# A change to a kernel

A Trainium2 kernel in Tile for eight cores. Each change is traced through the code before it is run; then its result is given, and at the end why.

## The inputs

From the reference program:

~~~python
D_MODEL = 2048
BATCH = 1
SEQ = 512
DEPTH = 1
HEAD_DIM = 64
N_HEADS_A = 16
N_HEADS_B = 16
N_KV_B = 2
REP_B = N_HEADS_B // N_KV_B
D_A = N_HEADS_A * HEAD_DIM
D_B = N_HEADS_B * HEAD_DIM
D_KV_B = N_KV_B * HEAD_DIM
D_MIX = D_A + D_B
IN_COLS = 3 * D_A + D_B + 2 * D_KV_B
N_ALIBI = N_HEADS_A + N_HEADS_B
DILATED_CFG = ((128, 1), (512, 4), (2048, 16))
SWA_WINDOW = 128
BLK = 128
D_FF = -(-(8 * D_MODEL) // (3 * 256)) * 256
EPS = 1e-6
kernel_name = "hybrid_dilated_swa_sink_alibi"
_drawn_inputs = setup_float32
def setup_float32(seed: int = 0) -> dict:
    key = jax.random.key(0)
    ks = jax.random.split(key, 12)
    f32 = jnp.float32
    x = jax.random.normal(ks[0], (BATCH, SEQ, D_MODEL), f32)
    attn_norm = 1.0 + 0.05 * jax.random.normal(ks[1], (DEPTH, D_MODEL), f32)
    w_in = jax.random.normal(ks[2], (DEPTH, D_MODEL, IN_COLS), f32) * D_MODEL ** -0.5
    sinks = 0.5 * jax.random.normal(ks[3], (DEPTH, N_HEADS_B), f32)
    out_norm_a = 1.0 + 0.05 * jax.random.normal(ks[4], (DEPTH, D_A), f32)
    out_norm_b = 1.0 + 0.05 * jax.random.normal(ks[5], (DEPTH, D_B), f32)
    w_out = jax.random.normal(ks[6], (DEPTH, D_MIX, D_MODEL), f32) * D_MIX ** -0.5
    ffn_norm = 1.0 + 0.05 * jax.random.normal(ks[7], (DEPTH, D_MODEL), f32)
    w_gate = jax.random.normal(ks[8], (DEPTH, D_MODEL, D_FF), f32) * D_MODEL ** -0.5
    w_up = jax.random.normal(ks[9], (DEPTH, D_MODEL, D_FF), f32) * D_MODEL ** -0.5
    w_down = jax.random.normal(ks[10], (DEPTH, D_FF, D_MODEL), f32) * D_FF ** -0.5
    final_norm = 1.0 + 0.05 * jax.random.normal(ks[11], (D_MODEL,), f32)
    return {"x": x, "attn_norm": attn_norm, "w_in": w_in, "sinks": sinks,
            "out_norm_a": out_norm_a, "out_norm_b": out_norm_b, "w_out": w_out,
            "ffn_norm": ffn_norm, "w_gate": w_gate, "w_up": w_up, "w_down": w_down,
            "final_norm": final_norm}
def setup_float32(seed=0):
    import zlib
    import numpy as np
    out = dict(_drawn_inputs(seed))
    spreads = {}
    factors = {}
    for name, (base, spread) in spreads.items():
        noise = np.random.default_rng([zlib.crc32(name.encode()), seed]).standard_normal(out[name].shape)
        drawn = base * np.exp(spread * noise) if base else spread * noise
        out[name] = __import__('jax').numpy.asarray(drawn.astype(out[name].dtype))
    for name, factor in factors.items():
        out[name] = (out[name] * factor).astype(out[name].dtype)
    return out
def setup_inputs():
    return {k: jnp.asarray(v).astype(jnp.bfloat16) for k, v in setup_float32(0).items()}
~~~

## The kernel

This version passes the check below.

~~~python
import contextlib
import numpy as np
from concourse import mybir
import concourse.bass as bass
from concourse.masks import make_identity
ALL = ("core_a", "core_b", "hbm")
BF = mybir.dt.bfloat16
F32 = mybir.dt.float32
ACT = mybir.ActivationFunctionType
ALU = mybir.AluOpType
AX = mybir.AxisListType
ET = mybir.EngineType
EPS = 1e-6
NEG = -1e30
D = 2048
def input_shard_spec():
    return {
        "sinks": (None, ALL),
        "out_norm_a": (None, ALL),
        "out_norm_b": (None, ALL),
        "w_out": (None, None, ALL),
        "ffn_norm": (None, ALL),
        "w_gate": (None, None, ALL),
        "w_up": (None, None, ALL),
        "w_down": (None, None, ALL),
        "final_norm": (ALL,),
    }
def tables():
    p = np.arange(128)[:, None]
    j = np.arange(512)[None, :]
    dist = 384 + p - j
    mult = ((dist <= 128).astype(np.float64) + (dist % 4 == 0) + (dist % 16 == 0)) * (dist >= 0)
    lnm = np.where(mult > 0, np.log(np.maximum(mult, 1e-9)), NEG).astype(np.float32)
    idx = np.arange(32, dtype=np.float64)
    s = np.exp2(-8.0 * (idx + 1.0) / 32)
    sa, sb = s[0::2], s[1::2]
    sl = np.stack([[-sa[2 * c], -sa[2 * c + 1], -sb[2 * c], -sb[2 * c + 1]] for c in range(8)])
    return lnm, np.broadcast_to(sl[:, None, :], (8, 128, 4)).astype(np.float32).copy()
def weave(dense, light):
    n, m = len(dense), len(light)
    i = 0
    for j, f in enumerate(light):
        f()
        upto = (j + 1) * n // m
        while i < upto:
            dense[i]()
            i += 1
    while i < n:
        dense[i]()
        i += 1
def kernel(tc, ins, outs):
    nc = tc.nc
    G = [list(range(8))]
    x = ins["x"][0]
    w_in = ins["w_in"][0]
    out = outs[0][0]
    lnm_np, sl_np = tables()
    lnm_d = nc.inline_tensor(lnm_np, name="lnm")
    sl_d = nc.inline_tensor(sl_np, name="slopes")
    def after(later, earlier):
        tc.add_manual_dep(later.ins, earlier.ins.name,
                          mybir.DependencyInfo(mybir.DependencyClass.Sync, mybir.DependencyReason.DATA), reason="order")
    with contextlib.ExitStack() as st:
        st.enter_context(tc.manual_schedule(engines={ET.PE, ET.DVE, ET.Activation, ET.Pool, ET.SP}))
        pool = st.enter_context(tc.sbuf_pool(name="sb", bufs=1))
        rot = st.enter_context(tc.sbuf_pool(name="rot", bufs=3))
        attn_cm = tc.sbuf_pool(name="attn", bufs=1, side="right")
        attn = attn_cm.__enter__()
        psum = st.enter_context(tc.psum_pool(name="ps", bufs=1))
        upl = st.enter_context(tc.sbuf_pool(name="upl", bufs=2))
        early_cm = tc.sbuf_pool(name="early", bufs=1)
        early = early_cm.__enter__()
        nbufs = {"mm": 3, "S": 2, "PT": 2, "po": 1}
        def bank(tag, shape, dt=F32):
            return psum.tile(shape, dt, tag=tag, name=tag, bufs=nbufs[tag])
        GX = pool.tile([128, 4, 8, 260], BF, name="GX")
        G2 = pool.tile([128, 4, 8, 258], BF, name="G2")
        AC = pool.tile([128, 2, 5, 8, 256], BF, name="AC")
        AR = pool.tile([128, 2, 4, 256], BF, name="AR")
        wd = pool.tile([128, 6, 8, 256], BF, name="wd")
        wdf = wd[:].rearrange("p j r f -> p (j r f)")
        acf = AC[:].rearrange("p h j r f -> p (h j r f)")
        xT = wdf[:, 0:8192].rearrange("p (k s) -> p k s", k=16)
        xs = [wdf[:, 8192:10240], wdf[:, 10240:12288], acf[:, 0:2048], acf[:, 2048:4096]]
        wkv = acf[:, 4096:8192].rearrange("p (k c) -> p k c", k=16)
        g2f = G2[:].rearrange("p t r f -> p (t r f)")
        X2 = GX[:].rearrange("p i r f -> p (i r f)")[:, 0:8256].rearrange("p (t r f) -> p t r f", t=4, r=8)
        cc = st.enter_context(
            tc.collective(replica_groups=G, shared_outs=[t[:] for t in (GX, G2, AC, AR)], sems=24)
        )
        sems = list(cc.sems)
        def bcast(dst, src, pattern, sizes=None):
            sem = sems.pop(0)
            inc = cc.remote_dma_broadcast_einops(dst.bitcast(F32), src.bitcast(F32), remote_sem=sem, repeat=pattern,
                                                 sizes=sizes)
            trig = cc.last_trigger
            cc.wait_inc(sem, inc, acquire=[dst])
            return trig
        xv = x.rearrange("(t p) d -> p t d", p=128)
        wA = [g2f[:, 4128 + 2048 * i:4128 + 2048 * i + 2048].rearrange("p (k c) -> p k c", k=16) for i in range(2)]
        wA.append(acf[:, 16896:18944].rearrange("p (k c) -> p k c", k=16))
        wA.append(acf[:, 10240:12288].rearrange("p (k c) -> p k c", k=16))
        wv = w_in.rearrange("(k p) c -> p k c", p=128)
        gains = early.tile([16, 128], BF, name="gains")
        gain2 = early.tile([4, 128], BF, name="gain2")
        aux = AR[:].rearrange("p h b f -> p (h b f)").bitcast(F32)
        lnm, dist = aux[:, 0:512], aux[:, 512:1024]
        slc = pool.tile([128, 4], F32, name="slc")
        snk = pool.tile([128, 2], BF, name="snk")
        def ld_x(t):
            nc.sync.dma_start(out=xs[t], in_=xv[:, t, :])
        def ld_wa(kc):
            for i in range(3):
                nc.sync.dma_start(out=wA[i][:, 4 * kc:4 * kc + 4, :],
                                  in_=wv[:, 4 * kc:4 * kc + 4, bass.ds(pid * 128 + 1024 * i, 128)])
        nc.scalar.dma_start(out=gains[0:16, :], in_=ins["attn_norm"][0].rearrange("(k p) -> k p", p=128))
        nc.scalar.dma_start(out=gain2[0:1, :], in_=ins["out_norm_a"][:, :])
        nc.scalar.dma_start(out=gain2[1:2, :], in_=ins["out_norm_b"][:, :])
        nc.scalar.dma_start(out=gain2[2:4, :], in_=ins["ffn_norm"][0].rearrange("(k p) -> k p", p=128))
        ld_x(0)
        ld_x(1)
        pid = nc.sync.partition_id()
        ld_wa(0)
        ld_wa(1)
        ld_wa(2)
        nc.sync.dma_start(out=lnm, in_=lnm_d[:, :])
        nc.sync.dma_start(out=slc[:], in_=sl_d[bass.ds(pid, 1), :, :].rearrange("o p f -> (o p) f"))
        nc.sync.dma_start(out=snk[:], in_=ins["sinks"][:, :].to_broadcast([128, 2]))
        ld_wa(3)
        for kc in range(2):
            nc.sync.dma_start(out=wkv[:, 8 * kc:8 * kc + 8, :], in_=wv[:, 8 * kc:8 * kc + 8, 4096:4352])
        for kc in range(2):
            nc.sync.dma_start(out=wA[3][:, 8 * kc:8 * kc + 8, :],
                              in_=wv[:, 8 * kc:8 * kc + 8, bass.ds(pid * 128 + 3072, 128)])
        ld_x(2)
        ld_x(3)
        wo = pool.tile([128, 16, 256], BF, name="wo")
        xo = pool.tile([128, 4, 256], BF, name="xo")
        gf = pool.tile([128, 256], BF, name="gf")
        def ld_wo(gate):
            for q in range(2):
                d = nc.sync.dma_start(out=wo[:, 8 * q:8 * q + 8, :],
                                      in_=ins["w_out"][0].rearrange("(k p) c -> p k c", p=128)[:, 8 * q:8 * q + 8, :])
                after(d, gate)
            nc.sync.dma_start(out=xo[:], in_=xv[:, :, bass.ds(pid * 256, 256)])
            nc.sync.dma_start(out=gf[:], in_=ins["final_norm"][:].rearrange("(o c) -> o c", o=1).to_broadcast([128, 256]))
        wgu = {}
        def load_up_block(b, p, gate, names=("w_gate", "w_up")):
            lo, hi = 256 * b, min(704, 256 * b + 256)
            for n in names:
                w = p.tile([128, 16, hi - lo], BF, name=f"{n}{b}", bufs=1)
                wgu[n, b] = w
                for q in range(2):
                    d = nc.sync.dma_start(out=w[:, 8 * q:8 * q + 8, :],
                                          in_=ins[n][0].rearrange("(k p) c -> p k c", p=128)[:, 8 * q:8 * q + 8, lo:hi])
                    if gate is not None:
                        after(d, gate)
        warm = pool.tile([128, 512], BF, name="warm")
        nc.vector.memset(warm[:], 0.5)
        idb = pool.tile([128, 128], BF, name="idb")
        make_identity(nc, idb[:])
        idf = pool.tile([128, 128], F32, name="idf")
        make_identity(nc, idf[:])
        onf = pool.tile([128, 128], F32, name="onf")
        nc.vector.memset(onf[:], 1.0)
        onb = pool.tile([128, 1], BF, name="onb")
        nc.vector.memset(onb[:], 1.0)
        mhalf = pool.tile([128, 4], F32, name="mhalf")
        nc.vector.memset(mhalf[:], -0.5)
        gc = pool.tile([128, 4], F32, name="gc")
        gcb = pool.tile([128, 16], BF, name="gcb")
        mhs = pool.tile([128, 1], F32, name="mhs")
        def rstd_from(dst, src, n):
            w = int(np.prod(dst.shape[1:]))
            nc.gpsimd.tensor_scalar(out=dst, in0=src, scalar1=1.0 / n, scalar2=EPS, op0=ALU.mult, op1=ALU.add)
            nc.gpsimd.tensor_tensor(out=dst, in0=dst, in1=mhalf[:, 0:w], op=ALU.pow)
        def bc_rows(dst, rstd, n):
            ps = bank("S", [128, 128 * n])
            for t in range(n):
                dg = rot.tile([128, 128], F32, name="dg")
                nc.vector.tensor_scalar(out=dg[:], in0=idf[:], scalar1=rstd[:, t:t + 1], scalar2=None, op0=ALU.mult)
                nc.tensor.matmul(ps[:, t * 128:(t + 1) * 128], onf[:], dg[:], start=True, stop=True)
            nc.scalar.copy(out=dst, in_=ps[:])
        nc.gpsimd.iota(dist, pattern=[[-1, 512]], base=384, channel_multiplier=1,
                       allow_small_or_imprecise_dtypes=True)
        mA = [attn.tile([128, 512], F32, name=f"mA{h}") for h in range(2)]
        mB = [attn.tile([128, 256], F32, name=f"mB{h}") for h in range(2)]
        nsk = pool.tile([128, 2], F32, name="nsk")
        LB0 = [attn.tile([128, 129], F32, name=f"LBz{h}") for h in range(2)]
        LB = [[attn.tile([128, 257], F32, name=f"LB{h}{i}") for i in range(2)] for h in range(2)]
        def biases():
            nc.vector.tensor_scalar(out=nsk[:], in0=snk[:], scalar1=-1.0, scalar2=None, op0=ALU.mult)
            for h in range(2):
                nc.vector.tensor_copy(out=LB0[h][:, 128:129], in_=nsk[:, h:h + 1])
                for i in range(2):
                    nc.vector.tensor_copy(out=LB[h][i][:, 256:257], in_=nsk[:, h:h + 1])
                nc.vector.scalar_tensor_tensor(out=mA[h][:], in0=dist, scalar=slc[:, h:h + 1], in1=lnm,
                                               op0=ALU.mult, op1=ALU.add)
                nc.gpsimd.tensor_scalar(out=mB[h][:], in0=dist[:, 256:512], scalar1=slc[:, 2 + h:3 + h], scalar2=None,
                                        op0=ALU.mult)
                nc.gpsimd.affine_select(out=mB[h][:], in_=mB[h][:], compare_op=ALU.is_ge, fill=NEG, base=128,
                                        pattern=[[-1, 256]], channel_multiplier=1)
                nc.gpsimd.affine_select(out=mB[h][:], in_=mB[h][:], compare_op=ALU.is_ge, fill=NEG, base=-1,
                                        pattern=[[1, 256]], channel_multiplier=-1)
        ssq = pool.tile([128, 4, 4], F32, name="ssq")
        rstd1 = pool.tile([128, 4], F32, name="rstd1")
        r1bc = attn.tile([128, 512], F32, name="r1bc")
        qT, kT, vA = [attn.tile([128, 512], BF, name=n) for n in ("qTa", "kTa", "vA")]
        qTb, kTb = [attn.tile([128, 512], BF, name=n) for n in ("qTb", "kTb")]
        vB = attn.tile([128, 256], BF, name="vB")
        acc = {}
        def x_tr(t, kh):
            def f():
                tp = bank("PT", [128, 8, 128], BF)
                for k in range(8):
                    nc.tensor.transpose(tp[:, k, :], xs[t][:, (8 * kh + k) * 128:(8 * kh + k + 1) * 128], idb[:])
                nc.vector.tensor_tensor(out=xT[:, 8 * kh:8 * kh + 8, t * 128:(t + 1) * 128], in0=tp[:],
                                        in1=gcb[:, 8 * kh:8 * kh + 8].unsqueeze(2).to_broadcast([128, 8, 128]),
                                        op=ALU.mult)
            return f
        def x_sq(t, q, n):
            w = D // n
            junk = acf[:, 14848:16896]
            nc.scalar.activation(out=junk[:, 0:w], in_=xs[t][:, q * w:(q + 1) * w], func=ACT.Square,
                                 accum_out=ssq[:, t, q:q + 1])
        def x_rstd(hf, n):
            ts = slice(2 * hf, 2 * hf + 2)
            if n == 1:
                rstd_from(rstd1[:, ts], ssq[:, ts, 0], D)
            else:
                nc.vector.reduce_sum(out=rstd1[:, ts], in_=ssq[:, ts, 0:n], axis=AX.X)
                rstd_from(rstd1[:, ts], rstd1[:, ts], D)
        def qkv_a(kc, hf):
            def f():
                if kc == 0:
                    acc["qk", hf] = bank("mm", [128, 2, 256])
                    acc["v", hf] = bank("mm", [128, 2, 128])
                qk, v = acc["qk", hf], acc["v", hf]
                for k in range(4 * kc, 4 * kc + 4):
                    r = xT[:, k, 256 * hf:256 * hf + 256]
                    nc.tensor.matmul(qk[:, 0, :], wA[0][:, k, :], r, start=k == 0, stop=k == 15, skip_group_check=True)
                    nc.tensor.matmul(qk[:, 1, :], wA[1][:, k, :], r, start=False, stop=k == 15, skip_group_check=True)
                    for t in range(2):
                        nc.tensor.matmul(v[:, t, :], xT[:, k, 256 * hf + t * 128:256 * hf + (t + 1) * 128],
                                         wA[2][:, k, :], start=(k == 0 and t == 0), stop=k == 15,
                                         skip_group_check=True)
                if kc == 3:
                    hs = slice(256 * hf, 256 * hf + 256)
                    nc.vector.scalar_tensor_tensor(out=qT[:, hs], in0=qk[:, 0, :], scalar=0.125, in1=r1bc[:, hs],
                                                   op0=ALU.mult, op1=ALU.mult)
                    nc.vector.tensor_tensor(out=kT[:, hs], in0=qk[:, 1, :], in1=r1bc[:, hs], op=ALU.mult)
                    for t in range(2):
                        nc.scalar.mul(vA[:, 256 * hf + t * 128:256 * hf + (t + 1) * 128], v[:, t, :],
                                      rstd1[:, 2 * hf + t:2 * hf + t + 1])
            return f
        wg = acf[:, 12288:14336].rearrange("p (k i c) -> p k i c", k=16, i=2)
        vTb = acf[:, 14336:14848]
        def kv_prep(kc):
            ks = slice(8 * kc, 8 * kc + 8)
            for i in range(2):
                nc.gpsimd.tensor_copy(out=wg[:, ks, i, :], in_=wkv[:, ks, bass.ds(grp * 64 + 128 * i, 64)])
        def kv(c, hf):
            def f():
                hs = slice(256 * hf, 256 * hf + 256)
                if c == 0:
                    acc["kv"] = bank("mm", [128, 256])
                p = acc["kv"]
                for k in range(8 * c, 8 * c + 8):
                    nc.tensor.matmul(p[:], wg[:, k, :, :].rearrange("p a b -> p (a b)"), xT[:, k, hs], start=k == 0,
                                     stop=k == 15)
                if c == 1:
                    nc.scalar.copy(out=vTb[64:128, hs], in_=p[64:128, :])
                    nc.vector.tensor_tensor(out=kTb[0:64, hs], in0=p[0:64, :], in1=r1bc[0:64, hs], op=ALU.mult)
                    nc.vector.tensor_copy(out=kTb[64:128, hs], in_=kTb[0:64, hs])
            return f
        def vb(hf):
            tp = bank("PT", [128, 2, 64], BF)
            for i in range(2):
                t = 2 * hf + i
                nc.tensor.transpose(tp[:, i, :], vTb[64:128, t * 128:(t + 1) * 128], idb[64:128, 64:128])
            for i in range(2):
                t = 2 * hf + i
                nc.scalar.mul(vB[:, t * 64:(t + 1) * 64], tp[:, i, :], rstd1[:, t:t + 1])
        def q_b(c, hf):
            def f():
                hs = slice(256 * hf, 256 * hf + 256)
                if c == 0:
                    acc["qb"] = bank("mm", [128, 256])
                for k in range(8 * c, 8 * c + 8):
                    nc.tensor.matmul(acc["qb"][:], wA[3][:, k, :], xT[:, k, hs], start=k == 0, stop=k == 15)
                if c == 1:
                    nc.vector.scalar_tensor_tensor(out=qTb[:, hs], in0=acc["qb"][:], scalar=0.125, in1=r1bc[:, hs],
                                                   op0=ALU.mult, op1=ALU.mult)
            return f
        trig = {}
        def attention(is_a, hf):
            q, k, v = (qT, kT, vA) if is_a else (qTb, kTb, vB)
            go, gcol = (0, 0) if is_a else (2, 1)
            st8 = {}
            def s1(t):
                def f():
                    k0 = 0 if is_a else max(0, t - 1)
                    nb = t + 1 - k0
                    nk = nb * 128
                    nm = rot.tile([128, 2], F32, name="nm", bufs=4)
                    ss = rot.tile([128, 2], F32, name="ss", bufs=4)
                    sps, Ls, Ps = [], [], []
                    for h in range(2):
                        hp = slice(64 * h, 64 * h + 64)
                        sp = bank("S", [128, 512])
                        nc.tensor.matmul(sp[:, 0:nk], q[hp, t * 128:(t + 1) * 128], k[hp, k0 * 128:k0 * 128 + nk],
                                         start=True, stop=True)
                        sps.append(sp)
                    for h in range(2):
                        if is_a:
                            L = attn.tile([128, 512], F32, name="L", bufs=3)
                            bias, init, ne = mA[h][:, 512 - nk:512], 3e38, nk
                        else:
                            L = LB0[h] if t == 0 else LB[h][t % 2]
                            bias, init, ne = mB[h][:, 256 - nk:256], nsk[:, h:h + 1], nk + 1
                        nc.vector.tensor_tensor_reduce(out=L[:, 0:nk], in0=sps[h][:, 0:nk], in1=bias, scale=-1.0,
                                                       scalar=init, op0=ALU.add, op1=ALU.min,
                                                       accum_out=nm[:, h:h + 1])
                        P = attn.tile([128, 513], BF, name="P", bufs=4)
                        nc.scalar.activation(out=P[:, 0:ne], in_=L[:, 0:ne], func=ACT.Exp, bias=nm[:, h:h + 1],
                                             scale=-1.0, accum_out=ss[:, h:h + 1])
                        Ps.append(P)
                    st8[t] = (k0, nb, nk, Ps, ss)
                return f
            def s1b(t):
                def f():
                    k0, nb, nk, Ps, ss = st8[t]
                    nc.vector.reciprocal(out=ss[:], in_=ss[:])
                    Pns = []
                    for h in range(2):
                        Pn = attn.tile([128, 512], BF, name="Pn", bufs=4)
                        nc.vector.tensor_scalar(out=Pn[:, 0:nk], in0=Ps[h][:, 0:nk], scalar1=ss[:, h:h + 1],
                                                scalar2=None, op0=ALU.mult)
                        Pns.append(Pn)
                    st8[t] = (k0, nb, nk, Pns)
                return f
            def s2(t):
                def f():
                    k0, nb, nk, Ps = st8[t]
                    pt = bank("PT", [128, 2, nk], BF)
                    for h in range(2):
                        for b in range(nb):
                            nc.tensor.transpose(pt[:, h, b * 128:(b + 1) * 128], Ps[h][:, b * 128:(b + 1) * 128], idb[:])
                    pts = attn.tile([128, 2, 512], BF, name="pts", bufs=2)
                    nc.vector.tensor_copy(out=pts[:, 0, 0:nk], in_=pt[:, 0, :])
                    nc.scalar.copy(out=pts[:, 1, 0:nk], in_=pt[:, 1, :])
                    st8[t] = (k0, nb, pts)
                return f
            def s3(t):
                def f():
                    k0, nb, pts = st8[t]
                    if t % 2 == 0:
                        st8["sq"] = attn.tile([128, 256], BF, name="sq", bufs=2)
                        st8["sd"] = attn.tile([128, 2, 130], BF, name="sd", bufs=4)
                    sq, sd = st8["sq"], st8["sd"]
                    po = bank("po", [128, 128])
                    for h in range(2):
                        hp = slice(64 * h, 64 * h + 64)
                        for b in range(nb):
                            kb = k0 + b
                            vv = (v[:, kb * 128 + 64 * h:kb * 128 + 64 * h + 64] if is_a
                                  else v[:, kb * 64:kb * 64 + 64])
                            nc.tensor.matmul(po[hp, :], vv, pts[:, h, b * 128:(b + 1) * 128], start=b == 0,
                                             stop=b == nb - 1)
                    i = t % 2
                    nc.scalar.activation(out=sq[:, 128 * i:128 * i + 128], in_=po[:], func=ACT.Square)
                    nc.vector.tensor_scalar(out=sd[:, i, 0:128], in0=po[:], scalar1=gc[:, gcol:gcol + 1], scalar2=None,
                                            op0=ALU.mult)
                return f
            def s4():
                sq, sd = st8["sq"], st8["sd"]
                pq = bank("po", [128, 2])
                for i in range(2):
                    nc.tensor.matmul(pq[:, i:i + 1], sq[:, 128 * i:128 * i + 128], onb[:], start=True, stop=True)
                nc.scalar.copy(out=sd[:, :, 128:130].bitcast(F32).rearrange("p t o -> p (t o)"), in_=pq[:])
                gw = GX[:, go + hf, :, :]
                trig[is_a, hf] = bcast(gw, sd[:].rearrange("p t f -> p (t f)"), "R p f -> S p R f")
            return {"s1": s1, "s1b": s1b, "s2": s2, "s3": s3, "s4": s4}
        x1 = pool.tile([128, 4, 256], F32, name="x1")
        rab = pool.tile([128, 2, 4], F32, name="rab")
        def w_out(hf):
            st8 = {}
            def part(t, i):
                def f():
                    if t % 2 == 0:
                        st8[i] = bank("mm", [128, 2, 256])
                    for r in range(8):
                        o = 130 * (t % 2)
                        nc.tensor.matmul(st8[i][:, t % 2, :], GX[:, 2 * i + hf, r, o:o + 128], wo[:, 8 * i + r, :], start=r == 0,
                                         stop=r == 7)
                return f
            def stats(i):
                def f():
                    for t in (2 * hf, 2 * hf + 1):
                        o = 130 * (t % 2) + 128
                        nc.vector.reduce_sum(out=rab[:, i, t:t + 1],
                                             in_=GX[:, 2 * i + hf, :, o:o + 2].bitcast(F32).rearrange("p r o -> p (r o)"), axis=AX.X)
                    ts = slice(2 * hf, 2 * hf + 2)
                    rstd_from(rab[:, i, ts], rab[:, i, ts], 1024)
                return f
            def fin_a(t):
                def f():
                    nc.vector.scalar_tensor_tensor(out=x1[:, t, :], in0=st8[0][:, t % 2, :], scalar=rab[:, 0, t:t + 1],
                                                   in1=xo[:, t, :], op0=ALU.mult, op1=ALU.add)
                return f
            def finx(t):
                def f():
                    x1b = rot.tile([128, 256], BF, name="x1b", bufs=2)
                    nc.vector.scalar_tensor_tensor(out=x1b[:], in0=st8[1][:, t % 2, :], scalar=rab[:, 1, t:t + 1],
                                                   in1=x1[:, t, :], op0=ALU.mult, op1=ALU.add)
                    st8["x", t] = x1b
                return f
            def fint(t):
                def f():
                    x1b = st8["x", t]
                    s2 = rot.tile([128, 258], BF, name="s2", bufs=4)
                    junk = rot.tile([128, 256], BF, name="junk", bufs=2)
                    nc.scalar.activation(out=junk[:, 0:256], in_=x1b[:], func=ACT.Square,
                                         accum_out=s2[:, 256:258].bitcast(F32))
                    tp = bank("PT", [128, 256], BF)
                    for c in range(2):
                        nc.tensor.transpose(tp[:, c * 128:(c + 1) * 128], x1b[:, c * 128:(c + 1) * 128], idb[:])
                    nc.vector.tensor_scalar(out=s2[:, 0:128], in0=tp[:, 0:128], scalar1=gc[:, 2:3],
                                            scalar2=None, op0=ALU.mult)
                    nc.vector.tensor_scalar(out=s2[:, 128:256], in0=tp[:, 128:256], scalar1=gc[:, 3:4],
                                            scalar2=None, op0=ALU.mult)
                    trig["x1", t] = bcast(G2[:, t, :, :], s2[:], "R p f -> S p R f")
                return f
            def finr(t):
                nc.vector.scalar_tensor_tensor(out=x1[:, t, :], in0=st8[1][:, t % 2, :], scalar=rab[:, 1, t:t + 1],
                                               in1=x1[:, t, :], op0=ALU.mult, op1=ALU.add)
            a, b = 2 * hf, 2 * hf + 1
            return {"A": [part(a, 0), part(b, 0)], "SA": stats(0), "FA": [fin_a(a), fin_a(b)], "SB": stats(1),
                    "B": [part(a, 1), part(b, 1)], "X": [finx(a), finx(b)], "T": [fint(a), fint(b)],
                    "R": lambda: (finr(a), finr(b))}
        rstd2 = pool.tile([128, 4], F32, name="rstd2")
        r2bc = pool.tile([128, 2, 256], F32, name="r2bc")
        def up_stats(hf):
            for t in (2 * hf, 2 * hf + 1):
                nc.vector.reduce_sum(out=rstd2[:, t:t + 1],
                                     in_=G2[:, t, :, 256:258].bitcast(F32).rearrange("p r o -> p (r o)"), axis=AX.X)
            ts = slice(2 * hf, 2 * hf + 2)
            rstd_from(rstd2[:, ts], rstd2[:, ts], D)
            bc_rows(r2bc[:, hf, :], rstd2[:, ts], 2)
        def up(j, hf):
            st8 = {}
            def rhs(k):
                return G2[:, 2 * hf:2 * hf + 2, k // 2, (k % 2) * 128:(k % 2) * 128 + 128]
            def mm(i, k0):
                def f():
                    if i == 0 and k0 == 0:
                        st8["p"] = bank("mm", [128, 2, 256] if j < 5 else [128, 1, 256])
                    w = wgu["wr"] if j == 5 else wgu[("w_gate", "w_up")[i], j // 2]
                    for k in range(k0, k0 + 8):
                        lw = w[:, k, :] if j == 5 else w[:, k, (j % 2) * 128:(j % 2) * 128 + 128]
                        nc.tensor.matmul(st8["p"][:, i, :].rearrange("p (t f) -> p t f", t=2), lw, rhs(k),
                                         start=k == 0, stop=k == 15)
                return f
            def fin():
                p = st8["p"]
                n = 128 if j < 5 else 64
                sl = upl.tile([128, 256], BF, name="sl")
                ac = upl.tile([128, 256], BF, name="ac", bufs=3)
                if j < 5:
                    gs = upl.tile([128, 2, 256], F32, name="gs")
                    nc.vector.tensor_tensor(out=gs[:], in0=p[:],
                                            in1=r2bc[:, hf:hf + 1, :].to_broadcast([128, 2, 256]), op=ALU.mult)
                    g, u = gs[:, 0, :], gs[:, 1, :]
                else:
                    gs = upl.tile([128, 2, 256], F32, name="gs")
                    nc.vector.tensor_tensor(out=gs[0:64, 0, :], in0=p[0:64, 0, :], in1=r2bc[0:64, hf, :], op=ALU.mult)
                    nc.vector.tensor_tensor(out=gs[0:64, 1, :], in0=p[64:128, 0, :], in1=r2bc[64:128, hf, :],
                                            op=ALU.mult)
                    g, u = gs[0:64, 0, :], gs[0:64, 1, :]
                nc.scalar.activation(out=sl[0:n], in_=g, func=ACT.Silu)
                nc.vector.tensor_tensor(out=ac[0:n], in0=sl[0:n], in1=u, op=ALU.mult)
                if j < 5:
                    bcast(AC[:, hf, j, :, :], ac[:], "R p f -> S p R f")
                else:
                    bcast(AR[:, hf, :, :], ac[0:64], "R (a b) f -> S (R a) b f", {"a": 16, "b": 4})
            ps = [mm(0, 0), mm(0, 8)] + ([mm(1, 0), mm(1, 8)] if j < 5 else [])
            last = ps.pop()
            return ps + [lambda: (last(), fin())]
        s3 = pool.tile([128, 4, 258], BF, name="s3")
        rf = pool.tile([128, 4], F32, name="rf")
        def down(t, lp, wd):
            pd = bank("mm", [128, 256])
            ts = slice((t % 2) * 128, (t % 2) * 128 + 128)
            for j in range(5):
                for r in range(8):
                    nc.tensor.matmul(pd[:], AC[:, t // 2, j, r, ts], wd[:, j, r, :], start=(j == 0 and r == 0), stop=False)
            for b in range(4):
                nc.tensor.matmul(pd[:], AR[:, t // 2, b, ts], wd[:, 5, b, :], start=False, stop=b == 3)
            x2 = lp.tile([128, 256], F32, name="x2")
            nc.vector.tensor_tensor(out=x2[:], in0=pd[:], in1=x1[:, t, :], op=ALU.add)
            junk = rot.tile([128, 256], BF, name="junk", bufs=2)
            nc.scalar.activation(out=junk[:, 0:256], in_=x2[:], func=ACT.Square, accum_out=s3[:, t, 256:258].bitcast(F32))
            nc.vector.tensor_tensor(out=s3[:, t, 0:256], in0=x2[:], in1=gf[:], op=ALU.mult)
            bcast(X2[:, t, :, :], s3[:, t, :], "R p f -> S p R f")
        def finish(t, lp):
            nc.vector.reduce_sum(out=rf[:, t:t + 1],
                                 in_=X2[:, t, :, 256:258].bitcast(F32).rearrange("p r o -> p (r o)"),
                                 axis=AX.X)
            rstd_from(rf[:, t:t + 1], rf[:, t:t + 1], D)
            ot = lp.tile([128, 8, 256], BF, name="ot")
            nc.vector.tensor_scalar(out=ot[:], in0=X2[:, t, :, 0:256], scalar1=rf[:, t:t + 1],
                                    scalar2=None, op0=ALU.mult)
            nc.sync.dma_start(out=out[t * 128:(t + 1) * 128, :], in_=ot[:].rearrange("p r c -> p (r c)"))
        def dummy(n):
            def f():
                ps = bank("po", [128, 512])
                for _ in range(n):
                    nc.tensor.matmul(ps[:], warm[:, 0:128], warm[:], start=True, stop=True)
            return f
        grp = nc.gpsimd.partition_id() // 4
        dummy(6)()
        gps = bank("S", [128, 16], BF)
        nc.tensor.transpose(gps[:], gains[:], idb[0:16, 0:16])
        nc.vector.tensor_copy(out=gcb[:], in_=gps[:])
        x_tr(0, 0)()
        x_sq(0, 0, 1)
        x_tr(0, 1)()
        x_tr(1, 0)()
        x_sq(1, 0, 1)
        x_tr(1, 1)()
        x_rstd(0, 1)
        gps2 = bank("S", [128, 4], BF)
        nc.tensor.transpose(gps2[:], gain2[:], idb[0:4, 0:4])
        nc.vector.tensor_copy(out=gc[:], in_=gps2[:])
        dummy(2)()
        qkv_a(0, 0)()
        dummy(2)()
        qkv_a(1, 0)()
        bc_rows(r1bc[:, 0:256], rstd1[:, 0:2], 2)
        dummy(2)()
        qkv_a(2, 0)()
        biases()
        dummy(2)()
        qkv_a(3, 0)()
        kv_prep(0)
        kv_prep(1)
        A = [attention(True, h) for h in range(2)]
        B = [attention(False, h) for h in range(2)]
        w0, w1 = w_out(0), w_out(1)
        def S(X, n, t):
            X[t // 2][n](t)()
        S(A, "s1", 0)
        S(A, "s1", 1)
        dummy(2)()
        S(A, "s1b", 0)
        S(A, "s2", 0)
        S(A, "s1b", 1)
        kv(0, 0)()
        S(A, "s3", 0)
        S(A, "s2", 1)
        kv(1, 0)()
        S(A, "s3", 1)
        vb(0)
        q_b(0, 0)()
        A[0]["s4"]()
        q_b(1, 0)()
        ld_wo(trig[True, 0])
        S(B, "s1", 0)
        x_tr(2, 0)()
        S(B, "s1", 1)
        S(B, "s1b", 0)
        S(B, "s2", 0)
        x_tr(2, 1)()
        S(B, "s1b", 1)
        S(B, "s3", 0)
        S(B, "s2", 1)
        x_sq(2, 0, 1)
        x_tr(3, 0)()
        x_tr(3, 1)()
        S(B, "s3", 1)
        qkv_a(0, 1)()
        B[0]["s4"]()
        x_sq(3, 0, 1)
        x_rstd(1, 1)
        load_up_block(0, pool, trig[False, 0])
        qkv_a(1, 1)()
        w0["SA"]()
        w0["A"][0]()
        w0["A"][1]()
        w0["FA"][0]()
        w0["FA"][1]()
        bc_rows(r1bc[:, 256:512], rstd1[:, 2:4], 2)
        qkv_a(2, 1)()
        qkv_a(3, 1)()
        S(A, "s1", 2)
        kv(0, 1)()
        w0["SB"]()
        w0["B"][0]()
        w0["B"][1]()
        w0["X"][0]()
        w0["X"][1]()
        S(A, "s1b", 2)
        kv(1, 1)()
        w0["T"][0]()
        w0["T"][1]()
        S(A, "s2", 2)
        S(A, "s1", 3)
        q_b(0, 1)()
        w0["R"]()
        S(A, "s3", 2)
        S(A, "s1b", 3)
        vb(1)
        q_b(1, 1)()
        S(A, "s2", 3)
        S(B, "s1", 2)
        S(A, "s3", 3)
        S(B, "s1b", 2)
        S(B, "s1", 3)
        A[1]["s4"]()
        load_up_block(1, pool, trig["x1", 1], ("w_gate",))
        load_up_block(1, pool, trig[True, 1], ("w_up",))
        S(B, "s2", 2)
        S(B, "s1b", 3)
        up_stats(0)
        U = {(j, h): up(j, h) for h in range(2) for j in range(6)}
        u = U[0, 0]
        u[0]()
        S(B, "s3", 2)
        S(B, "s2", 3)
        u[1]()
        S(B, "s3", 3)
        nc.scalar.activation(out=mhs[:], in_=onf[:, 0:1], func=ACT.Silu)
        u[2]()
        B[1]["s4"]()
        early_cm.__exit__(None, None, None)
        attn_cm.__exit__(None, None, None)
        lp = st.enter_context(tc.sbuf_pool(name="lp", bufs=2, side="right", reuse_waits="tile"))
        wgu["wr"] = wr = lp.tile([128, 16, 128], BF, name="wr", bufs=1)
        u[3]()
        w1["SA"]()
        w1["A"][0]()
        w1["A"][1]()
        w1["FA"][0]()
        w1["FA"][1]()
        for f in U[1, 0]:
            f()
        w1["SB"]()
        w1["B"][0]()
        w1["B"][1]()
        w1["X"][0]()
        w1["X"][1]()
        u = U[2, 0]
        u[0]()
        w1["T"][0]()
        w1["T"][1]()
        w1["R"]()
        u[1]()
        u[2]()
        u[3]()
        load_up_block(2, lp, trig["x1", 3])
        nc.gpsimd.tensor_copy(out=wr[:, :, 0:64], in_=wgu["w_gate", 2][:, :, 128:192])
        nc.gpsimd.tensor_copy(out=wr[:, :, 64:128], in_=wgu["w_up", 2][:, :, 128:192])
        wdv = ins["w_down"][0].rearrange("(r f) c -> r f c", r=8)
        for r in range(8):
            d = nc.sync.dma_start(out=wd[:, 0:5, r, :], in_=wdv[r, 0:640, :].rearrange("(j p) c -> p j c", p=128))
        for r in range(8):
            d = nc.sync.dma_start(out=wd[16 * r:16 * r + 16, 5, 0:4, :],
                                  in_=wdv[r, 640:704, :].rearrange("(a b) c -> a b c", b=4))
        for j in range(3, 6):
            for f in U[j, 0]:
                f()
            if j == 4:
                up_stats(1)
        for j in range(6):
            for f in U[j, 1]:
                f()
        for t in range(4):
            down(t, lp, wd)
            if t > 0:
                finish(t - 1, lp)
        finish(3, lp)
~~~

## The check

Each version is built for the chip and then run in the instruction-level simulator with its race detector on. The run must end, and the outputs must be finite and agree with the reference within bounds. A version can fail by a data race, a semaphore race, a deadlock, NaN or inf, wrong values, a read of memory that it has not written, or a refusal by the build. The simulator fills memory that was never written with NaN and refuses most reads of bytes that still belong to an earlier tile. Tile gives a tile its slot at its first write; tiles of one tag take their slots in the order in which the code first writes them, while other ready work may be reordered; a deadlock over slots is found when the kernel is built. The race detector takes semaphore waits and drains, with what follows from them, as order. Queue order serves between TensorE's matmuls and transposes, except in the row-tile case below; on another engine it does not order a compute instruction's write after an earlier compute instruction's read, whatever the distance. It also counts as data races, when nothing orders them, two engines on one PSUM bank and 32-partition quadrant, reads included; two matmuls from different row tiles of one tiling mode into one bank and quadrant; and two Pool instructions in which different Q7 cores both read or both write the same 16 partitions, the cores being counted from each operand's start partition. A wait on an engine's compute instruction covers its earlier compute instructions. Most reads of SBUF or PSUM bytes last written under another tensor's name are refused, padding included.

## Change 1, to the kernel above

~~~diff
--- before.py
+++ after.py
@@ -121,7 +121,9 @@
         ld_x(1)
         pid = nc.sync.partition_id()
         ld_wa(0)
+        ld_x(2)
         ld_wa(1)
+        ld_x(3)
         ld_wa(2)
         nc.sync.dma_start(out=lnm, in_=lnm_d[:, :])
         nc.sync.dma_start(out=slc[:], in_=sl_d[bass.ds(pid, 1), :, :].rearrange("o p f -> (o p) f"))
@@ -132,8 +134,6 @@
         for kc in range(2):
             nc.sync.dma_start(out=wA[3][:, 8 * kc:8 * kc + 8, :],
                               in_=wv[:, 8 * kc:8 * kc + 8, bass.ds(pid * 128 + 3072, 128)])
-        ld_x(2)
-        ld_x(3)
         wo = pool.tile([128, 16, 256], BF, name="wo")
         xo = pool.tile([128, 4, 256], BF, name="xo")
         gf = pool.tile([128, 256], BF, name="gf")
@@ -347,8 +347,7 @@
                         for b in range(nb):
                             nc.tensor.transpose(pt[:, h, b * 128:(b + 1) * 128], Ps[h][:, b * 128:(b + 1) * 128], idb[:])
                     pts = attn.tile([128, 2, 512], BF, name="pts", bufs=2)
-                    nc.vector.tensor_copy(out=pts[:, 0, 0:nk], in_=pt[:, 0, :])
-                    nc.scalar.copy(out=pts[:, 1, 0:nk], in_=pt[:, 1, :])
+                    (nc.scalar.copy if t == 3 and is_a else nc.vector.tensor_copy)(out=pts[:, :, 0:nk], in_=pt[:])
                     st8[t] = (k0, nb, pts)
                 return f
             def s3(t):
@@ -369,8 +368,7 @@
                                              stop=b == nb - 1)
                     i = t % 2
                     nc.scalar.activation(out=sq[:, 128 * i:128 * i + 128], in_=po[:], func=ACT.Square)
-                    nc.vector.tensor_scalar(out=sd[:, i, 0:128], in0=po[:], scalar1=gc[:, gcol:gcol + 1], scalar2=None,
-                                            op0=ALU.mult)
+                    nc.scalar.mul(sd[:, i, 0:128], po[:], gc[:, gcol:gcol + 1])
                 return f
             def s4():
                 sq, sd = st8["sq"], st8["sd"]
@@ -532,15 +530,23 @@
         gps2 = bank("S", [128, 4], BF)
         nc.tensor.transpose(gps2[:], gain2[:], idb[0:4, 0:4])
         nc.vector.tensor_copy(out=gc[:], in_=gps2[:])
-        dummy(2)()
         qkv_a(0, 0)()
+        x_tr(2, 0)()
+        x_tr(2, 1)()
+        x_sq(2, 0, 1)
         dummy(2)()
         qkv_a(1, 0)()
         bc_rows(r1bc[:, 0:256], rstd1[:, 0:2], 2)
-        dummy(2)()
+        x_tr(3, 0)()
+        x_tr(3, 1)()
+        x_sq(3, 0, 1)
+        qkv_a(0, 1)()
+        x_rstd(1, 1)
+        qkv_a(1, 1)()
         qkv_a(2, 0)()
         biases()
-        dummy(2)()
+        qkv_a(2, 1)()
+        bc_rows(r1bc[:, 256:512], rstd1[:, 2:4], 2)
         qkv_a(3, 0)()
         kv_prep(0)
         kv_prep(1)
@@ -549,9 +555,10 @@
         w0, w1 = w_out(0), w_out(1)
         def S(X, n, t):
             X[t // 2][n](t)()
+        dummy(1)()
         S(A, "s1", 0)
         S(A, "s1", 1)
-        dummy(2)()
+        qkv_a(3, 1)()
         S(A, "s1b", 0)
         S(A, "s2", 0)
         S(A, "s1b", 1)
@@ -563,79 +570,69 @@
         vb(0)
         q_b(0, 0)()
         A[0]["s4"]()
+        ld_wo(trig[True, 0])
         q_b(1, 0)()
-        ld_wo(trig[True, 0])
         S(B, "s1", 0)
-        x_tr(2, 0)()
         S(B, "s1", 1)
+        kv(0, 1)()
         S(B, "s1b", 0)
         S(B, "s2", 0)
-        x_tr(2, 1)()
         S(B, "s1b", 1)
+        kv(1, 1)()
         S(B, "s3", 0)
         S(B, "s2", 1)
-        x_sq(2, 0, 1)
-        x_tr(3, 0)()
-        x_tr(3, 1)()
+        S(A, "s1", 2)
+        q_b(0, 1)()
         S(B, "s3", 1)
-        qkv_a(0, 1)()
+        vb(1)
+        S(A, "s1b", 2)
+        q_b(1, 1)()
         B[0]["s4"]()
-        x_sq(3, 0, 1)
-        x_rstd(1, 1)
         load_up_block(0, pool, trig[False, 0])
-        qkv_a(1, 1)()
+        S(A, "s2", 2)
+        S(A, "s1", 3)
         w0["SA"]()
         w0["A"][0]()
         w0["A"][1]()
         w0["FA"][0]()
         w0["FA"][1]()
-        bc_rows(r1bc[:, 256:512], rstd1[:, 2:4], 2)
-        qkv_a(2, 1)()
-        qkv_a(3, 1)()
-        S(A, "s1", 2)
-        kv(0, 1)()
+        S(A, "s3", 2)
+        S(A, "s1b", 3)
+        S(A, "s2", 3)
         w0["SB"]()
         w0["B"][0]()
         w0["B"][1]()
         w0["X"][0]()
         w0["X"][1]()
-        S(A, "s1b", 2)
-        kv(1, 1)()
+        S(A, "s3", 3)
+        S(B, "s1", 2)
         w0["T"][0]()
         w0["T"][1]()
-        S(A, "s2", 2)
-        S(A, "s1", 3)
-        q_b(0, 1)()
         w0["R"]()
-        S(A, "s3", 2)
-        S(A, "s1b", 3)
-        vb(1)
-        q_b(1, 1)()
-        S(A, "s2", 3)
-        S(B, "s1", 2)
-        S(A, "s3", 3)
-        S(B, "s1b", 2)
-        S(B, "s1", 3)
         A[1]["s4"]()
         load_up_block(1, pool, trig["x1", 1], ("w_gate",))
         load_up_block(1, pool, trig[True, 1], ("w_up",))
+        S(B, "s1b", 2)
+        S(B, "s1", 3)
         S(B, "s2", 2)
         S(B, "s1b", 3)
+        S(B, "s3", 2)
+        S(B, "s2", 3)
+        S(B, "s3", 3)
+        nc.scalar.activation(out=mhs[:], in_=onf[:, 0:1], func=ACT.Silu)
+        dummy(2)()
+        B[1]["s4"]()
         up_stats(0)
         U = {(j, h): up(j, h) for h in range(2) for j in range(6)}
         u = U[0, 0]
         u[0]()
-        S(B, "s3", 2)
-        S(B, "s2", 3)
         u[1]()
-        S(B, "s3", 3)
-        nc.scalar.activation(out=mhs[:], in_=onf[:, 0:1], func=ACT.Silu)
         u[2]()
-        B[1]["s4"]()
         early_cm.__exit__(None, None, None)
         attn_cm.__exit__(None, None, None)
         lp = st.enter_context(tc.sbuf_pool(name="lp", bufs=2, side="right", reuse_waits="tile"))
         wgu["wr"] = wr = lp.tile([128, 16, 128], BF, name="wr", bufs=1)
+        load_up_block(2, lp, trig[False, 1])
         u[3]()
         w1["SA"]()
         w1["A"][0]()
@@ -657,12 +654,12 @@
         u[1]()
         u[2]()
         u[3]()
-        load_up_block(2, lp, trig["x1", 3])
         nc.gpsimd.tensor_copy(out=wr[:, :, 0:64], in_=wgu["w_gate", 2][:, :, 128:192])
         nc.gpsimd.tensor_copy(out=wr[:, :, 64:128], in_=wgu["w_up", 2][:, :, 128:192])
         wdv = ins["w_down"][0].rearrange("(r f) c -> r f c", r=8)
         for r in range(8):
             d = nc.sync.dma_start(out=wd[:, 0:5, r, :], in_=wdv[r, 0:640, :].rearrange("(j p) c -> p j c", p=128))
+            after(d, trig["x1", 3])
         for r in range(8):
             d = nc.sync.dma_start(out=wd[16 * r:16 * r + 16, 5, 0:4, :],
                                   in_=wdv[r, 640:704, :].rearrange("(a b) c -> a b c", b=4))
~~~

### Trace

1. Hunks in order.
   - Loads: `ld_x(2)` moves after `ld_wa(0)` and `ld_x(3)` after `ld_wa(1)` on the SP queue. They write xs[2] = acf 0:2048 and xs[3] = acf 2048:4096.
   - s2: two half copies of pt become one copy of [128, 2, nk], on ScalarE for t == 3 of A and on VectorE otherwise.
   - s3: the scaled copy of po into sd moves from VectorE to `nc.scalar.mul`.
   - Prologue: x_tr(2), x_tr(3), x_sq and `x_rstd(1, 1)` move up. `qkv_a(0, 1)`, `qkv_a(1, 1)` and `qkv_a(2, 1)` go between the hf = 0 chunks, and `qkv_a(3, 1)` comes after A's s1(1). Several dummies go. Tags touched: mm, PT, S, po.
   - Attention body: kv, q_b and vb of hf 1 and A's tiles 2 and 3 move up. `ld_wo` moves before `q_b(1, 0)`.
   - Tail: B's tiles 2 and 3 finish before `up_stats(0)`. `load_up_block(2, lp, ...)` moves up, gated by trig[False, 1]. The wd loads gain `after(d, trig["x1", 3])`.

2. Loads. Does the early write to xs[2] or xs[3] hit bytes in use? acf 0:4096 is apart from wkv (4096:8192), wA[3] (10240:12288), wg (12288:14336), vTb (14336:14848), junk (14848:16896) and wA[2] (16896:18944). Nothing else in the prologue uses 0:4096, and both loads precede x_tr(2) and x_tr(3) in the code. The line `xs = [... acf[:, 0:2048], acf[:, 2048:4096]]` closes it.

3. s2 copy. pt is `bank("PT", [128, 2, nk], BF)`, so `in_=pt[:]` is [128, 2, nk], the shape of `pts[:, :, 0:nk]`. With nk = 512 the tile is 2 × 512 × 2 = 2048 bytes, one bank. One engine now reads the bank instead of two. Both engines may read PSUM at bf16, per the Trainium skill's PSUM page.

4. s3 multiply. `nc.scalar.mul(sd[:, i, 0:128], po[:], gc[:, gcol:gcol + 1])` reads fp32 PSUM, scales by a [128, 1] fp32 pointer and writes bf16 to SBUF. That is legal for ScalarE. gc is written by `nc.vector.tensor_copy(out=gc[:], in_=gps2[:])` before any attention. The Square on the same po is on ScalarE too.

5. Prologue, PT and S. x_tr(2, 0) and x_tr(2, 1) each take one PT slot of 2, freed by the xT multiply on VectorE, which waits only on PE. bc_rows takes one S slot, freed by `nc.scalar.copy`. gps and gps2 on S are freed by VectorE copies. These rotate without holding.

6. Prologue, mm, by hand. `nbufs = {"mm": 3, "S": 2, "PT": 2, "po": 1}` is unchanged. It takes 3 + 2 + 2 + 1 = 8 banks, all of PSUM.
   - `qkv_a(0, 0)`: kc == 0 runs `acc["qk", hf] = bank("mm", [128, 2, 256])` and `acc["v", hf] = bank("mm", [128, 2, 128])`. First writes: qk0 in slot 0, v0 in slot 1.
   - `qkv_a(1, 0)`: accumulates k = 4..7 into both, with no release.
   - `qkv_a(0, 1)`: kc == 0 again. The k = 0 matmul on `qk[:, 0, :]` takes slot 2 for qk1. The matmul on `v[:, 0, :]` is v1's first write and wants a fourth mm slot.

7. Could v1 get a slot? Slot 0 comes free when qk0's last reader is done. Its readers are the qT and kT lines under `if kc == 3`, that is, in `qkv_a(3, 0)`. Slot 1 comes free after `nc.scalar.mul(vA[...], v[:, t, :], ...)`, in the same branch. Both need the matmuls of k = 8..15 from `qkv_a(2, 0)` and `qkv_a(3, 0)`. In the new text these stand after `qkv_a(0, 1)` and `qkv_a(1, 1)`. Slot 2 holds qk1 itself, read only in `qkv_a(3, 1)`, later still.

8. May v1 share a bank? v is 2 × 128 × 4 = 1024 bytes, but PSUM tiles are padded to a bank and one tag's slots have the size of its largest tile. Two v tiles therefore take two slots. The four accumulators qk0, v0, qk1 and v1 are live together against three slots.

9. Could PE run `qkv_a(2, 0)` and `qkv_a(3, 0)` first? The context is `tc.manual_schedule(engines={ET.PE, ET.DVE, ET.Activation, ET.Pool, ET.SP})`, which names PE, so its order is taken as the written one. v1's first matmul waits for the release of qk0 or v0. That release waits for VectorE or ScalarE instructions, which wait for PE matmuls queued behind v1's. This is a closed cycle.
   In the old order all four hf = 0 chunks ran before `qkv_a(0, 1)`, so qk0 and v0 were gone by then. There w0's A accumulator took the third slot between hf = 1 chunks, and FA freed it before `kv(0, 1)`.

10. Attention body, briefly. A's s1(2) takes two P tiles of 4 after B's s1b(0) and s1b(1) have read theirs. Pn, also 4, is read by s2 before reuse. `vb(1)` follows `kv(1, 1)`, which writes vTb. sd has 4 slots for four broadcasts. `ld_wo(trig[True, 0])` comes after `A[0]["s4"]()`, which sets that trigger.

11. Tail, briefly. `trig[False, 1]` is set by `B[1]["s4"]()` before `load_up_block(2, ...)`, and lp is opened just before it with `reuse_waits="tile"`, so the loads wait for the attn tiles they overlay. `trig["x1", 3]` is set by `w1["T"][1]()` before the wd loop. Neither gate points forward, so neither makes a cycle.

12. Weighing. The operand changes in s2 and s3 look legal, and the moved loads touch free bytes. The mm tag is certain trouble: a fourth live accumulator on three slots, whose release lies behind the blocked matmul on the same queue. It depends on no timing and would be met when slots are assigned, before any value is computed. The forecast is a deadlock over PSUM slots, reported at build, at the first write of `acc["v", 1]`.

Verdict before the run: it deadlocks (chance of passing: 3 in 100).

### Result

The version deadlocked.

~~~text
concourse.bass_interp.DeadlockException: Deadlock detected!
Tile mm_353 (needed by I-356, InstMatmult from kernel.py::244) is waiting for a slot of tag 'mm' (without tag= or offset=, a tile's tag is its name) of pool 'ps' (bufs=3); all of that tag's slots are held by mm_265, mm_266, mm_352.
If the tiles on a line above must be live at the same time, raise bufs= for their tag or give some of them another tag.
Core 0, ins I-357, InstMatmult from kernel.py::244 deadlocked waiting for instruction I-356, InstMatmult from kernel.py::244 to start in instruction I-357
Core 0, ins I-358, InstMatmult from kernel.py::241 deadlocked waiting for instruction I-357, InstMatmult from kernel.py::244 to start in instruction I-358
Core 0, ins I-359, InstMatmult from kernel.py::242 deadlocked waiting for instruction I-358, InstMatmult from kernel.py::241 to start in instruction I-359
Core 0, ins I-360, InstMatmult from kernel.py::244 deadlocked waiting for instruction I-359, InstMatmult from kernel.py::242 to start in instruction I-360
Core 0, ins I-360, InstMatmult from kernel.py::244 deadlocked waiting for instruction I-357, InstMatmult from kernel.py::244 to start in instruction I-360
Core 0, ins I-362, InstMatmult from kernel.py::241 deadlocked waiting for instruction I-359, InstMatmult from kernel.py::242 to start in instruction I-362
Core 0, ins I-362, InstMatmult from kernel.py::241 deadlocked waiting for instruction I-361, InstMatmult from kernels/tile_own_a
~~~

## Trying a fix

Steps 6 and 7 found this: mm_353 is v1, needed by I-356; mm_265, mm_266 and mm_352 are qk0, v0 and qk1, filling bufs=3. The repair must put `qkv_a(3, 0)` ahead of `qkv_a(0, 1)`, since PSUM has no ninth bank.

~~~diff
--- before.py
+++ after.py
@@ -541,12 +541,12 @@
         x_tr(3, 1)()
         x_sq(3, 0, 1)
-        qkv_a(0, 1)()
         x_rstd(1, 1)
-        qkv_a(1, 1)()
         qkv_a(2, 0)()
         biases()
-        qkv_a(2, 1)()
         bc_rows(r1bc[:, 256:512], rstd1[:, 2:4], 2)
         qkv_a(3, 0)()
+        qkv_a(0, 1)()
+        qkv_a(1, 1)()
+        qkv_a(2, 1)()
         kv_prep(0)
         kv_prep(1)
~~~

qk1 takes the third slot, and v1 waits only for the reads of qk0 or v0 that `qkv_a(3, 0)` has already issued. At most three mm tiles are then needed at once; kv and q_b follow `qkv_a(3, 1)`. Recounted P, Pn, pts, sq, S, PT and po also turn over without a cycle. The remaining risk is a race or a collective ordering fault in the moved attention and up-block loads, which the build-time deadlock hid. Chance of passing: 77 in 100.

The patched version passed the check.

The run confirms that the slot cycle is gone and shows no second fault; the patched version was not run on a chip. The patch cures the fault. It gives up the interleaving of `qkv_a(0, 1)`, `qkv_a(1, 1)` and `qkv_a(2, 1)` with hf 0's chunks. "The repair must put `qkv_a(3, 0)` ahead" is too strong: by count, both v tiles (2 × 1024 bytes per partition) could share one bank, with one `start=True`; that is not tested.

## Why change 1 failed

A tile's first write deadlocks when all slots of its tag are held and every slot's release waits for matmuls queued behind that write on the same queue. The rule follows from slots given at first write and from PE keeping the written order under `manual_schedule`. Before the change, the same two `bank("mm", ...)` lines were safe because `qkv_a(3, 0)` came before `qkv_a(0, 1)`.

On a chip. The build stops while the instructions are being ordered, so no program exists and nothing reaches a chip.

The trace in hindsight. Steps 6 to 9 decided it, and their counts hold: 3 + 2 + 2 + 1 = 8 banks, and v's 2 × 128 × 4 = 1024 bytes per partition padded to a bank. Step 1 is too wide in saying that the wd loads gain the gate, since only the loop over `wd[:, 0:5, r, :]` does. Step 9 rested on a reading of `manual_schedule` as keeping PE order; the message, where v matmul I-357 waits for I-356 to start, fits it. The failing run stopped too early to test steps 2 to 4, 10 and 11 in full. The patched version's pass fits them, among them step 11's claim about `reuse_waits="tile"`, which rests on a builder rule that is not printed; no run tested any of them alone.

To carry over. When accumulation groups are interleaved in a manually ordered queue, count the accumulators open at once per tag against its bufs, up to the read that frees each. Once all slots are held, open a further one only where the reads that free a slot wait for nothing queued behind its first write.
